# A change to a kernel

A Trainium2 kernel in raw Bass. Each change is traced through the code before it is run; then its result is given, and at the end why.

## The inputs

From the reference program:

~~~python
D_MODEL = 1024
BATCH = 1
SEQ = 256
DEPTH = 2
N_A = DEPTH // 2
N_B = DEPTH - N_A
CONV_W = 3
HEAD_DIM = 64
N_HEADS = D_MODEL // HEAD_DIM
N_KV_HEADS = 4
GROUP = N_HEADS // N_KV_HEADS
WINDOW = 128
BLOCK = 128
ROT_DIM = HEAD_DIM // 4
ROPE_THETA = 500000.0
D_FF = ((8 * D_MODEL // 3 + 255) // 256) * 256
EPS = 1e-6
NEG = -1e30
DEPTH_2 = 1
MLA_HEADS = 8
Q_LORA_RANK = 256
KV_LORA_RANK = 128
QK_NOPE_DIM = 64
QK_ROPE_DIM = 32
V_HEAD_DIM = 64
MLA_SCALE = (QK_NOPE_DIM + QK_ROPE_DIM) ** -0.5
Q_BLOCK = 128
RET_HEADS = 8
RET_HEAD_DIM = 64
RET_CHUNK = 128
D_MIX = MLA_HEADS * V_HEAD_DIM + RET_HEADS * RET_HEAD_DIM
D_FF_2 = 2816
ROPE_THETA_2 = 10000.0
IN_SIZES = (Q_LORA_RANK, KV_LORA_RANK, QK_ROPE_DIM,
            RET_HEADS * RET_HEAD_DIM, RET_HEADS * RET_HEAD_DIM,
            RET_HEADS * RET_HEAD_DIM, RET_HEADS * RET_HEAD_DIM)
D_IN = sum(IN_SIZES)
SPLIT_POINTS = tuple(int(s) for s in np.cumsum(IN_SIZES)[:-1])
_drawn_inputs = setup_inputs
def setup_inputs(seed=0):
    out = dict(first_inputs(seed))
    for name, value in second_inputs(seed + 1).items():
        if name != "x":
            out[name + "_2"] = value
    return out
def setup_inputs(seed=0):
    import zlib
    import numpy as np
    out = dict(_drawn_inputs(seed))
    spreads = {}
    factors = {'b_sinks': 4.022,
     'ffn1_norm_2': 8.0,
     'mix_norm_2': 7.213,
     'q_norm_2': 8.0,
     'kv_norm_2': 8.0,
     'ffn2_norm_2': 23.341}
    for name, (base, spread) in spreads.items():
        noise = np.random.default_rng([zlib.crc32(name.encode()), seed]).standard_normal(out[name].shape)
        drawn = base * np.exp(spread * noise) if base else spread * noise
        out[name] = __import__('jax').numpy.asarray(drawn.astype(out[name].dtype))
    for name, factor in factors.items():
        out[name] = (out[name] * factor).astype(out[name].dtype)
    return out
~~~

## The kernel

This version passes the check below. Parts that the changes do not touch are left out, as marked.

~~~python
import math
from contextlib import ExitStack
import numpy as np
import concourse.bass as bass
from concourse import mybir
F32 = mybir.dt.float32
F32R = mybir.dt.float32r
BF16 = mybir.dt.bfloat16
I32 = mybir.dt.int32
ALU = mybir.AluOpType
ACT = mybir.ActivationFunctionType
AX = mybir.AxisListType
P = 128
D = 1024
KT = D // P
SEQ = 256
EPS = 1e-6
NEG = -1e30
HEADS, KV_HEADS, HD = 16, 4, 64
PAIRS = HEADS // 2
ROT_HALF = 8
MLA_HEADS, NOPE, PE_DIM, QK = 8, 64, 32, 96
Q_RANK, KV_RANK = 256, 128
LATENT = Q_RANK + KV_RANK + PE_DIM
RET_HEADS, RHALF = 8, 32
MLA_SCALE = QK ** -0.5
CHUNK = 1024
RING = 12
RAW = 4
EARLY = 4
class Phase:
    def __init__(self, mixer, index, first_chunk, first_block):
        self.mixer, self.index = mixer, index
        self.nb, self.cols, self.kd = (8, 384, 1) if mixer else (11, 512, 2)
        self.cg = KT * self.cols // CHUNK
        self.first_chunk, self.first_block = first_chunk, first_block
        self.chunks = self.nb * (self.cg + self.kd)
    def g_chunk(self, b):
        return self.first_chunk + b * self.cg + max(b - 1, 0) * self.kd
    def d_chunk(self, b):
        return self.first_chunk + min(b + 2, self.nb) * self.cg + b * self.kd
FIRST = KT * 384 // CHUNK
MIX = Phase(True, 0, -FIRST, 0)
FFN1 = Phase(False, 1, MIX.first_chunk + MIX.chunks, MIX.nb)
B_FIRST = FFN1.first_chunk + FFN1.chunks
B_WO = B_FIRST + 12
FFN2 = Phase(False, 3, B_WO + 8, FFN1.first_block + FFN1.nb)
FFN3 = Phase(False, 4, FFN2.first_chunk + FFN2.chunks, FFN2.first_block + FFN2.nb)
C_FIRST = FFN3.first_chunk + FFN3.chunks
C_X = [C_FIRST, C_FIRST + 4, C_FIRST + 8, C_FIRST + 15, C_FIRST + 19]
C_U = C_FIRST + 12
C_WO = C_X[4] + 4
FFN4 = Phase(False, 6, C_WO + 8, FFN3.first_block + FFN3.nb)
N_CHUNKS = FFN4.first_chunk + FFN4.chunks
B_INDEX, C_INDEX, LAST = 2, 5, 7
POST_NORMS = 4
GAIN = {0: 0, 1: 8, 2: 16, "q": 24, 3: 32, 4: 40, 5: 48, 6: 56}
GAIN_LAT = 64
CONV = 67
FEATS = CONV + 24
C_ID, C_FEATS = 0, 128
C_ROPE = C_FEATS + FEATS
C_MASK = C_ROPE + 32
C_INV = C_MASK + 2 * P
C_REL = C_INV + 32
C_HALF = C_REL + 4 * P
CONSTS = C_HALF + 2
# ... lines 68 to 75 stand in the diff
def heads_of(n):
    a, b = n // 3, n % 3
    return (0, a, 0, 4, 1) if b == 0 else (1, a, 2 * (b - 1), 2, 2)
def exps_until(n, p):
    return 2 * sum(heads_of(i)[3] for i in range(n)) + (p + 1) * heads_of(n)[3]
def columns(n, p):
    t, a, first, count, _ = heads_of(n)
    return slice(8 * a + 4 * p + first, 8 * a + 4 * p + first + count)
def walk_prep(step, t, phase):
    step("turn", t, phase)
    step("parts", t, phase)
def split(step, c):
    step("high", c)
    step("low", c)
def refill(step, freed, n=None):
# ... lines 91 to 130 stand in the diff
    step("D", 1, 0, shift)
    step("T", 1, 1, shift)
# ... lines 133 to 146 stand in the diff
        freed += [*range(g + 2, g + ph.cg), ph.d_chunk(b - 1)]
    else:
        step("R", g + 1, ph.cg - 1, shift)
    step("T", 1, b, shift)
    if b < ph.nb - 2:
        step("R", ph.d_chunk(b - 1), ph.kd, shift)
    step("Y", 1, b, shift)
def walk_last_follower(ph, step, freed):
    b = ph.nb - 1
    g = ph.g_chunk(b)
    early = 0 if ph.mixer else 2
    step("R", g, early, 0)
    step("G", 1, b, 0)
    step("turn", 0, ph.index + 1)
    step("D", 1, b - 1, 0)
    step("parts", 0, ph.index + 1)
    freed += [*range(g + early, g + ph.cg), *range(ph.d_chunk(b - 1), ph.d_chunk(b - 1) + ph.kd)]
    step("T", 1, b, 0)
    if ph.mixer:
        step("Y", 1, b, 0)
    refill(step, freed, 2 if ph.mixer else 3)
def last_product(ph, step, freed):
    step("D", 1, ph.nb - 1, 0)
    step("tail", 1, ph.index)
    freed += range(ph.d_chunk(ph.nb - 1), ph.d_chunk(ph.nb - 1) + ph.kd)
def walk_mixer(ph, step, freed):
    for s in range(ph.nb):
        walk_block_step(ph, s, 0, step, freed)
    step("D", 0, ph.nb - 1, 0)
    step("tail", 0, ph.index)
    step("join", 0, ph.index)
    walk_last_follower(ph, step, freed)
def walk_ffn_step(ph, s, shift, step, freed, open_end=None):
    step("G", 0, s, shift)
    if s == 0:
        if open_end:
            open_end()
            step("T", 0, 0, shift)
            refill(step, freed, 1)
            step("join", 1, ph.index - 1)
            refill(step, freed, 2)
        else:
            walk_prep(step, 1, ph.index)
            step("T", 0, 0, shift)
            refill(step, freed)
        return
    if s == 1 and open_end:
        walk_prep(step, 1, ph.index)
    step("V", 0, s, shift)
    if s >= 2:
        step("T", 1, s - 2, shift)
    step("D", 0, s - 1, shift)
    refill(step, freed)
    walk_ffn_follower(ph, s - 1, shift, step)
def walk_ffn_follower(ph, b, shift, step):
    g, first, last = ph.g_chunk(b), b == 0, b == ph.nb - 1
    early = 2 if first else 3
    step("R", g, early, shift)
    step("G", 1, b, shift)
    if not last:
        step("V", 1, b, shift)
        step("T", 0, b + 1, shift)
    step("R", g + early, ph.cg - early, shift)
    if not first:
        step("D", 1, b - 1, shift)
    if not first and not last:
        step("R", ph.d_chunk(b - 1), ph.kd, shift)
def walk_ffn(eng, ph, step, trips, freed, open_end=None):
# ... lines 215 to 217 left out
    with eng.Fori(0, trips) as turn:
        for s in range(3, 3 + per):
            walk_ffn_step(ph, s, turn, step, freed)
# ... lines 221 to 223 left out
    if ph is FFN4:
        step("T", 1, last - 1, 0)
        walk_ffn_follower(ph, last, 0, step)
        step("T", 1, last, 0)
        step("D", 0, last, 0)
        step("D", 1, last, 0)
        step("finish",)
        return
    step("D", 0, last, 0)
    step("tail", 0, ph.index)
    step("join", 0, ph.index)
    step("T", 1, last - 1, 0)
# ... lines 236 to 318 left out
    for kt in range(3, 6):
# ... lines 320 to 327 left out
    for kt in range(6, 8):
# ... lines 329 to 344 left out
    for kt in range(5, 7):
# ... lines 346 to 428 left out
    refill(step, freed, 1)
    project(4, 1, 3)
    step("decay", 6)
    step("RPV", 0)
    step("RS", 1)
    step("RM", 1)
    step("decay", 7)
    refill(step, freed, 1)
    output(0, 0)
    step("RPV", 1)
    step("RS", 2)
    step("gate", 1)
    step("SQ", 0)
    step("RM", 2)
    refill(step, freed, 1)
    output(0, 1)
    step("MAT", 1)
    step("RPV", 2)
    step("RS", 3)
    step("RM", 3)
    refill(step, freed, 1)
    step("silu",)
    output(0, 2)
    step("VAR", 0)
    step("GNvar", 0)
    step("RPV", 3)
    refill(step, freed, 1)
    step("SQ", 1)
    output(0, 3)
    step("GNout", 0)
    step("VAR", 1)
    step("GNvar", 1)
    output(1, 0)
    step("GNout", 1)
    refill(step, freed, 1)
    output(1, 1)
    step("GT", 0)
    step("RY", 0)
    output(1, 2)
    step("RL", 0)
    step("GT", 1)
    step("RY", 1)
    output(1, 3)
    step("RL", 1)
    refill(step, freed, 4)
    for kt in range(4, 8):
        output(0, kt)
    step("tail", 0, C_INDEX)
    step("join", 0, C_INDEX)
    for kt in range(4, 6):
        output(1, kt)
    refill(step, freed, 1)
    walk_prep(step, 0, C_INDEX + 1)
    for kt in range(6, 8):
        output(1, kt)
    step("tail", 1, C_INDEX)
    step("join", 1, C_INDEX)
    refill(step, freed, 2)
# ... lines 487 to 509 stand in the diff
    def end_of_attention():
        step("O", 1, KT - 1)
        freed.append(B_WO + KT - 1)
        step("tail", 1, B_INDEX)
    walk_ffn(eng, FFN1, lambda *a: step(*a, ph=FFN1), 4, freed, lambda: end_of(MIX))
    walk_attention(lambda *a: step(*a, ph=None), freed, lambda: end_of(FFN1))
    walk_ffn(eng, FFN2, lambda *a: step(*a, ph=FFN2), 4, freed, end_of_attention)
    walk_ffn(eng, FFN3, lambda *a: step(*a, ph=FFN3), 4, freed, lambda: end_of(FFN2))
    walk_latent(lambda *a: step(*a, ph=None), freed, lambda: end_of(FFN3))
    walk_ffn(eng, FFN4, lambda *a: step(*a, ph=FFN4), 3, freed)
def two_pi_parts():
    parts, rest = [], 2 * math.pi
    for _ in range(5):
        unit = 2.0 ** (math.floor(math.log2(rest)) - 6)
        parts.append(math.floor(rest / unit) * unit)
        rest -= parts[-1]
    return parts
def build(nc, x_in, x_turned, stream, consts_in, table_in, pos_in, posts_in, out):
    with ExitStack() as ctx:
        def sem(name):
            return ctx.enter_context(nc.semaphore(name))
        def rows2(name):
            return [sem(f"{name}{t}") for t in range(2)]
        at = [(nc.sbuf_base + 63) // 64 * 64]
        def place(name, shape, dt, offset=None):
            size = int(np.prod(shape[1:])) * (2 if dt == BF16 else 4)
            if offset is None:
                offset = at[0]
                at[0] += (size + 63) // 64 * 64
            assert offset + size <= nc.sbuf_usable_end, (name, offset + size)
            return nc.alloc_sbuf_tensor_at(name, shape, dt, offset=offset)
        raw = place("raw", [P, RAW * CHUNK], F32)
        w_high_at = at[0]
        w_high = place("w_high", [P, RING * CHUNK], F32R)
        w_low = place("w_low", [P, RING * CHUNK], F32R)
        xTh = [place(f"xTh{t}", [P, KT, P], F32R) for t in range(2)]
        xt_at = at[0]
        xTl = [place(f"xTl{t}", [P, KT, P], F32R) for t in range(2)]
        xt = [place(f"xt{t}", [P, D], F32, xt_at + 4 * D * t) for t in range(2)]
        h = [place(f"h{t}", [P, D], F32) for t in range(2)]
        post = place("post", [P, D], F32)
        junk = [place(f"junk{t}", [P, D], BF16) for t in range(2)]
        consts = place("consts", [P, CONSTS], F32)
        table = place("table", [P, TAB], F32)
        stat = place("stat", [P, 64], F32)
        pos_i = place("pos_i", [P, 2], I32)
        trig = place("trig", [P, 8, 64], F32)
        decay_t = place("decay_t", [P, 8, 16], F32)
        mx = [place(f"mx{t}", [P, 16], F32) for t in range(2)]
        negm = [place(f"negm{t}", [P, 16], F32) for t in range(2)]
        lsum = [place(f"lsum{t}", [P, 16], F32) for t in range(2)]
        lrec = [place(f"lrec{t}", [P, 16], F32) for t in range(2)]
        gn = [place(f"gn{i}", [P, 4, 8], F32) for i in range(2)]
        nsink = place("nsink", [P, 16], F32)
        at[0] += (w_high_at - at[0]) % 512
        actT_at = at[0]
        aTh = [place(f"aTh{t}", [P, 2, P], F32R) for t in range(2)]
# ... lines 567 to 570 left out
        hg = [place(f"hg{t}", [P, D], F32) for t in range(2)]
# ... lines 572 to 645 left out
        pD = [ctx.enter_context(nc.psum_tensor(f"pD{t}", [P, D], F32)) for t in range(2)]
# ... lines 647 to 711 left out
        def gate_bank(ph, t, b):
            return pD[t][:, 512:D] if ph.mixer and b == 0 else pG[t][:]
# ... lines 714 to 751 left out
        def _(sp):
            def start(ph):
# ... lines 754 to 761 left out
                sp.dma_start(xt[0][:, 512:D], x_turned[0, :, 512:D]).then_inc(xt_right, 16)
# ... lines 763 to 783 left out
            def low(c, ph):
                load_behind(c, 0)
            def refill(first, n, shift, ph):
                for c in range(first + RING, first + RING + n):
                    if c < N_CHUNKS:
                        load_behind(c, shift)
# ... lines 790 to 798 left out
            steps = dict(start=start, low=low, R=refill, V=V, finish=finish)
            walk(sp, lambda name, *a, ph=None: steps[name](*a, ph) if name in steps else None)
        @block.gpsimd
        def _(pool):
# ... lines 803 to 806 left out
                pool.wait_ge(pool_chain, links[0])
            def start(ph):
                link(pool.memset(half_neg, -0.5))
                link(pool.memset(one_neg, -1.0))
                for i in range(3):
                    pool.memset(cv[i][:, 0:2], 0.0).then_inc(halo_zero, 1)
            def load_tables():
                pool.wait_ge(w_split, TABLES_AFTER)
                pool.dma_start(table[:], table_in).then_inc(tables_loaded, 16)
                pool.dma_start(consts[:, C_ROPE:CONSTS], consts_in[:, C_ROPE:CONSTS]).then_inc(tables_loaded, 16)
                pool.dma_start(pos_i[:], pos_in).then_inc(tables_loaded, 16)
                pool.dma_start(post[:], posts_in[0].partition_broadcast(P)).then_inc(post_loaded, 16)
            def tables():
                pool.wait_ge(tables_loaded, 48)
                link(pool.tensor_copy(pos_f, pos_i[:]))
                for t in range(2):
                    link(pool.tensor_scalar(ang[:, 32 * t:32 * t + 32], inv_freq, pos_f[:, t:t + 1], None, ALU.mult))
                magic = 1.5 * 2.0 ** 23
                for unit in (4096.0, 1.0):
                    link(pool.tensor_scalar(kang, ang, 1.0 / (unit * 2 * math.pi), magic, ALU.mult, ALU.add))
                    link(pool.tensor_scalar(kang, kang, magic, None, ALU.subtract))
                    for part in two_pi_parts():
                        link(pool.tensor_scalar(tang, kang, -part * unit, None, ALU.mult))
                        link(pool.tensor_tensor(ang, ang, tang, ALU.add))
                link(pool.tensor_scalar(cang, ang, math.pi / 2, None, ALU.add))
                link(pool.tensor_scalar(tang, cang, math.pi, -2 * math.pi, ALU.is_gt, ALU.mult))
                link(pool.tensor_tensor(cang, cang, tang, ALU.add))
                link(pool.tensor_scalar(cang, cang, 3.1415925, -3.1415925, ALU.min, ALU.max))
                pool.tensor_scalar(ang, ang, 3.1415925, -3.1415925, ALU.min, ALU.max).then_inc(angles_ready, 1)
                dec = table[:, T_DECAY:T_DECAY + 16]
                link(pool.tensor_scalar(lg_r2, dec, -1.0, 0.0, ALU.mult, ALU.max))
                link(pool.tensor_scalar(lg_ax, dec, 0.0, None, ALU.max))
                pool.tensor_tensor(lg_ax, lg_ax, lg_r2, ALU.add).then_inc(angles_ready, 1)
            def log_decays():
                pool.wait_ge(e_ready, 1)
                link(pool.tensor_scalar(lg_s, lg_e, 2.0, None, ALU.add))
                link(pool.tensor_tensor(lg_s, lg_s, one_neg, ALU.pow))
                link(pool.tensor_tensor(lg_s, lg_s, lg_e, ALU.mult))
                link(pool.tensor_tensor(lg_z, lg_s, lg_s, ALU.mult))
                link(pool.tensor_scalar(lg_p, lg_z, 1.0 / 17, 1.0 / 15, ALU.mult, ALU.add))
                for n in (13, 11, 9, 7, 5, 3, 1):
                    link(pool.tensor_tensor(lg_p, lg_p, lg_z, ALU.mult))
                    link(pool.tensor_scalar(lg_p, lg_p, 1.0 / n, None, ALU.add))
                link(pool.tensor_tensor(lg_p, lg_p, lg_s, ALU.mult))
                link(pool.tensor_scalar(lg_p, lg_p, 2.0, None, ALU.mult))
                link(pool.tensor_tensor(lg_p, lg_p, lg_r2, ALU.add))
                pool.tensor_scalar(lg, lg_p, -1.0, None, ALU.mult).then_inc(lg_ready, 1)
            def low_right(t, high, low, number):
                pool.wait_ge(xh_ready[t], 2 * number + 2)
                pool.tensor_tensor(low[t][:, 4:8, :].rearrange("p k r -> p (k r)"), hg[t][:, 512:1024],
                                   high[t][:, 4:8, :].rearrange("p k r -> p (k r)").bitcast(F32),
                                   ALU.subtract).then_inc(xT_right[t], 1)
            def second(t, ph):
                low_right(t, x2h, x2l, x_number(B_INDEX, 1))
            def root(t, p):
                pool.wait_ge(ss_ready[t], 2 * (p + 1))
                link(pool.tensor_scalar(ms[t], ss[t][:, 0:1], ss[t][:, 1:2], EPS, ALU.add, ALU.add))
# ... lines 864 to 876 stand in the diff
                if k < POST_NORMS:
                    pool.wait_ge(pss_ready[t], 2 * (k + 1))
                    link(pool.tensor_scalar(pms[t], pss[t][:, 0:1], pss[t][:, 1:2], EPS, ALU.add, ALU.add))
                    pool.tensor_tensor(prr[t], pms[t], half_neg[:, 0:1], ALU.pow).then_inc(pr_ready[t], 1)
                    if t == 1:
                        pool.wait_ge(h_ready[0], 2 * (k + 1))
                        pool.wait_ge(h_ready[1], 2 * (k + 1))
                        pool.dma_start(post[:], posts_in[k + 1].partition_broadcast(P)).then_inc(post_loaded, 16)
            def rope(t, part, ph):
                if t == 0 and part == 0:
                    return
                pool.wait_ge(qkv_ready[t], 2 + part)
                n = 8 if part else 12
                qk = qkv[t][:, (1024 if part else 256):(1536 if part else 1024)].rearrange("p (a f) -> p a f", f=HD)
                a, b = qk[:, :, 0:ROT_HALF], qk[:, :, ROT_HALF:2 * ROT_HALF]
                co, si = (rope1[:, t, i, :].unsqueeze(1).broadcast_to([P, n, ROT_HALF]) for i in range(2))
                tmp = [x[:, 0:n, :] for x in rtmp]
                pool.wait_ge(rope_done, 2 * (2 * part + t))
                pool.tensor_tensor(tmp[0], a, co, ALU.mult)
                pool.tensor_tensor(tmp[1], b, si, ALU.mult)
                pool.tensor_tensor(tmp[2], b, co, ALU.mult)
                link(pool.tensor_tensor(tmp[3], a, si, ALU.mult))
                pool.tensor_tensor(a, tmp[0], tmp[1], ALU.subtract).then_inc(rope_done, 1)
                pool.tensor_tensor(b, tmp[2], tmp[3], ALU.add).then_inc(rope_done, 1)
            def S(n, ph):
                for p in range(2):
                    if n == 0:
                        pool.wait_ge(tables_loaded, 48)
                    else:
                        pool.wait_ge(p_ready, exps_until(n - 1, p))
                    _, _, _, count, keys = heads_of(n)
                    pool.tensor_copy(unit(sm, n, p, 1)[:, :, P * keys:P * keys + 1],
                                     table[:, T_SINK:T_SINK + 16][:, columns(n, p)].unsqueeze(2)).then_inc(sink_set, 1)
            def LAT(t, ph):
                pool.wait_ge(lat_ss, 2 * t + 2)
                link(pool.tensor_scalar(lms[t][:, 0:1], lss[t][:, 0:1], 1.0 / Q_RANK, EPS, ALU.mult, ALU.add))
                link(pool.tensor_scalar(lms[t][:, 1:2], lss[t][:, 1:2], 1.0 / KV_RANK, EPS, ALU.mult, ALU.add))
                pool.tensor_tensor(lrr[t], lms[t], half_neg[:, 0:2], ALU.pow).then_inc(lr_ready, 1)
            def VC(t, ph):
                pool.wait_ge(vm_ready, t + 1)
                z = rv[t][:].rearrange("p (a f) -> p a f", f=HD)
                pool.tensor_tensor(z, z, gn[t][:, 0, :].unsqueeze(2).broadcast_to([P, RET_HEADS, HD]), ALU.subtract).then_inc(vc_ready, 1)
            def decay(hd, ph):
                pool.wait_ge(dm_exp, 3 * (hd + 1))
                pool.tensor_tensor(dm[hd][:, P:2 * P], dm[hd][:, P:2 * P], dtmp[hd % 2][:], ALU.mult).then_inc(dm_ready, 1)
            def GNvar(part, ph):
                g = gn[part]
                pool.wait_ge(gn_var, part + 1)
                pool.tensor_tensor(g[:, 3, :], g[:, 2, :], half_neg, ALU.pow).then_inc(gn_r, 1)
            def finish(ph):
                def weighted(t, cols):
                    return pool.tensor_tensor(hg[t][:, cols], h[t][:, cols], post[:, cols], ALU.mult)
                pool.wait_ge(post_loaded, 16 * (POST_NORMS + 1))
                pool.wait_ge(end_m, 1)
                pool.tensor_tensor(rr[0], ms[0], half_neg[:, 0:1], ALU.pow).then_inc(end_r, 1)
                pool.wait_ge(h_ready[1], 2 * FFN4.index + 1)
                weighted(1, slice(0, 512)).then_inc(end_w, 1)
                pool.wait_ge(end_m, 2)
                pool.tensor_tensor(rr[1], ms[1], half_neg[:, 0:1], ALU.pow).then_inc(end_r, 1)
            steps = {f.__name__: f for f in (start, parts, norm, second, finish, tail, rope, S, LAT, VC, decay, GNvar)}
            in_loop = ("G", "D", "T", "Y", "R")
            def step(name, *args, ph=None):
                if name in steps:
                    steps[name](*args, ph)
            walk(NoLoop(), lambda name, *a, ph=None: None if name in in_loop else step(name, *a, ph=ph))
        @block.scalar
        def _(sc):
# ... lines 944 to 952 left out
            def refill(first, n, shift, ph):
                for c in range(first + RING, first + RING + n):
                    if c < N_CHUNKS:
                        split_high(c + shift * RING, c, shift)
# ... lines 957 to 961 left out
            def high(c, ph):
                split_high(c, c, 0)
            def square(t, p, half):
# ... lines 965 to 969 left out
                sc.activation(junk[t][:, cols], h[t][:, cols], ACT.Square, scale=D ** -0.5,
                              accum_out=ss[t][:, half:half + 1]).then_inc(ss_ready[t], 1)
            def high_parts(t, high, n):
                for half in range(2):
                    sc.wait_ge(hg_ready[t], n + half + 1)
                    sc.activation(high[t][:, 4 * half:4 * half + 4, :].rearrange("p k r -> p (k r)"),
                                  hg[t][:, 512 * half:512 * half + 512], ACT.Copy).then_inc(xh_ready[t], 1)
            def norm(t, ph):
                square(t, 0, 0)
                square(t, 0, 1)
            def turn(t, p, ph):
                if p > 0:
                    square(t, p, 0)
            def parts(t, p, ph):
# ... lines 984 to 990 left out
            def finish(ph):
# ... lines 992 to 996 left out
                sc.activation(junk[1][:, third], h[1][:, third], ACT.Square, scale=D ** -0.5,
                              accum_out=ss[1][:, 1:2]).then_inc(ss_ready[1], 1)
                sc.wait_ge(h_ready[1], 2 * (LAST - 1) + 3)
                sc.activation(junk[1][:, fourth], h[1][:, fourth], ACT.Square, scale=D ** -0.5,
# ... lines 1001 to 1009 left out
            def tail(t, k, ph):
                if k < POST_NORMS:
                    for half in range(2):
                        branch_done(sc, t, k, half)
                        cols = slice(512 * half, 512 * half + 512)
                        sc.activation(junk[t][:, cols], pD[t][:, cols], ACT.Square, scale=D ** -0.5,
                                      accum_out=pss[t][:, half:half + 1]).then_inc(pss_ready[t], 1)
            def G(t, b, shift, ph):
# ... lines 1018 to 1020 left out
                elif ph.mixer and b == 0:
# ... lines 1022 to 1026 left out
                sc.activation(gate[t][:], gate_bank(ph, t, b)[:, 0:256], ACT.Copy if ph.mixer else ACT.Silu,
                              scale=rr[t]).then_inc(gate_ready[t], 1)
            def T(t, b, shift, ph):
                if ph.mixer:
# ... lines 1031 to 1042 left out
                else:
                    if t == 1 and b:
                        sc.wait_ge(w_freed, freed_by(ph, b - 1, True) + shift * RING)
                    if turned_by_pe(ph, t, b):
                        sc.wait_ge(actT_psum[t], MIX.nb + network(ph) + 1)
# ... lines 1048 to 1054 left out
            def Y(t, b, shift, ph):
# ... lines 1056 to 1069 left out
            def E(n, ph):
                t, count = heads_of(n)[0], heads_of(n)[3]
                for p in range(2):
# ... lines 1073 to 1076 left out
                    first = columns(n, p).start
                    for x in range(count):
                        sc.activation(unit(pr, n, p, 1)[:, x, :], unit(sm, n, p, 1)[:, x, :], ACT.Exp,
                                      bias=negm[t][:, first + x:first + x + 1],
                                      accum_out=lsum[t][:, first + x:first + x + 1]).then_inc(p_ready, 1)
# ... lines 1082 to 1180 left out
            steps = dict(start=start, exp_table=exp_table, high=high, R=refill, turn=turn, parts=parts, norm=norm, second=second, finish=finish,
                         tail=tail, G=G, T=T, Y=Y, proj=proj, QKT=QKT, E=E, PT=PT, AT=AT, X=X, LAT=LAT, U=U, MT=MT, ME=ME, MPT=MPT, RT=RT, decay=decay, gate=gate_r, silu=silu, MAT=MAT, SQ=SQ, RY=RY)
            walk(sc, lambda name, *a, ph=None: steps[name](*a, ph) if name in steps else None)
        @block.vector
        def _(ve):
# ... lines 1186 to 1195 left out
            def refill(first, n, shift, ph):
                for c in range(first + RING, first + RING + n):
                    if c < N_CHUNKS:
                        split_low(c + shift * RING, c)
# ... lines 1200 to 1205 left out
            def low(c, ph):
# ... lines 1207 to 1215 left out
            def low_left(t, high, low, number):
                ve.wait_ge(xh_ready[t], 2 * number + 1)
                ve.tensor_tensor(low[t][:, 0:4, :].rearrange("p k r -> p (k r)"), hg[t][:, 0:512],
                                 high[t][:, 0:4, :].rearrange("p k r -> p (k r)").bitcast(F32),
                                 ALU.subtract).then_inc(xT_left[t], 1)
            def turn(t, p, ph):
# ... lines 1222 to 1229 left out
            def parts(t, p, ph):
# ... lines 1231 to 1285 left out
            def G(t, b, shift, ph):
                n = ph.first_block + b + 1 + shift * (RING // (ph.cg + ph.kd))
                ve.wait_ge(gate_ready[t], n)
                if ph.mixer:
# ... lines 1290 to 1300 left out
            def T(t, b, shift, ph):
                n = ph.first_block + b + 1 + shift * (RING // (ph.cg + ph.kd))
                if ph.mixer:
# ... lines 1304 to 1317 left out
            def Y(t, b, shift, ph):
# ... lines 1319 to 1458 left out
                ve.tensor_tensor(gated, gated, r, ALU.mult).then_inc(gs_ready, 1)
            def RY(t, ph):
                ve.wait_ge(catT_psum[t], 1)
                ve.wait_ge(ros_ready, 2)
                ve.tensor_tensor(yo[t][:].rearrange("p (i r) -> p i r", i=4), roS[:, :, P * t:P * (t + 1)],
                                 pG[t][:].rearrange("p (i r) -> p i r", i=4), ALU.mult).then_inc(yo_ready, 1)
            def MAT(t, ph):
                ve.wait_ge(cath_ready[t], 1)
                ve.tensor_tensor(xTl[t][:, 0:4, :].rearrange("p k r -> p (k r)"), pD[t][:, 512:1024],
                                 xTh[t][:, 0:4, :].rearrange("p k r -> p (k r)").bitcast(F32), ALU.subtract).then_inc(catT_ready[t], 1)
            def RL(t, ph):
                ve.wait_ge(cath_ready[t], 2)
                ve.tensor_tensor(xTl[t][:, 4:8, :].rearrange("p k r -> p (k r)"), yo[t][:],
                                 xTh[t][:, 4:8, :].rearrange("p k r -> p (k r)").bitcast(F32), ALU.subtract).then_inc(catT_ready[t], 1)
            steps = dict(start=start, low=low, R=refill, turn=turn, parts=parts, second=second, finish=finish, tail=tail, join=join, G=G, V=V, T=T, Y=Y,
                         rope=rope, QKT=QKT, S=S, N=N, AT=AT, LAT=LAT, U=U, RROPE=RROPE, RSUM=RSUM, MT=MT, MS=MS, MN=MN, VC=VC, RT=RT, RM=RM, GNvar=GNvar, GNout=GNout,
                         MAT=MAT, RY=RY, RL=RL)
            walk(ve, lambda name, *a, ph=None: steps[name](*a, ph) if name in steps else None)
        @block.tensor
        def _(pe):
            def three_passes(dst, ah, al, where, n, start, stop):
                hi, lo = w_high[:, where:where + n], w_low[:, where:where + n]
                pe.matmul(dst, ah, hi, start=start, stop=False)
                pe.matmul(dst, ah, lo, start=False, stop=False)
                return pe.matmul(dst, al, hi, start=False, stop=stop)
            def turned(dst, src):
                return pe.transpose(dst, src, ident)
            def start(ph):
                pe.wait_ge(warm_ready, 1)
                for _ in range(WARM_UPS):
                    pe.matmul(pD[1][:, 0:512], warm[:, 0:P], warm[:], start=True, stop=True)
                pe.wait_ge(ident_loaded, 16)
            def first(t, ph):
                for kt in range(KT):
                    if kt % 4 == 0:
                        pe.wait_ge(hg_ready[t], kt // 4 + 1)
                    if t == 0:
                        for i in range((kt * MIX.cols + CHUNK - 1) // CHUNK, ((kt + 1) * MIX.cols - 1) // CHUNK + 1):
                            pe.wait_ge(first_loaded[i], 16)
                    mm = pe.matmul(gate_bank(MIX, t, 0)[:, 0:MIX.cols], hg[t][:, kt * P:(kt + 1) * P],
                                   first_w[:, kt * MIX.cols:(kt + 1) * MIX.cols], start=kt == 0, stop=kt == KT - 1)
                mm.then_inc(first_done1 if t else g_done0, 1)
            def turn(t, p, ph):
                if p == 0:
                    return
                for kt in range(KT):
                    if kt % 4 == 0:
                        pe.wait_ge(h_ready[t], 2 * (p - 1) + kt // 4 + 1)
                    mm = turned((pG, pT)[kt // 4][t][:, kt % 4 * P:(kt % 4 + 1) * P], h[t][:, kt * P:(kt + 1) * P])
                    if kt % 4 == 3:
                        mm.then_inc(hT_psum[t], 1)
            def G(t, b, shift, ph):
                if ph.mixer and b == 0:
                    return
                c0 = ph.g_chunk(b)
                have = 0
                if b and not ph.mixer:
                    pe.wait_ge(act_ready[t], ph.first_block + b + shift * (RING // (ph.cg + ph.kd)))
# ... lines 1517 to 1524 stand in the diff
                    mm = three_passes(pG[t][:, 0:ph.cols], xTh[t][:, kt, :], xTl[t][:, kt, :], slot(c0 + kt * ph.cols // CHUNK) + kt * ph.cols % CHUNK, ph.cols,
                                      kt == 0, kt == KT - 1)
                    have = need
                    if t == 1 and (kt + 1) * ph.cols // CHUNK > kt * ph.cols // CHUNK:
                        mm.then_inc(w_freed, 1)
                    if t == 0 and kt == KT - 1:
                        mm.then_inc(g_done0, 1)
            def turn_gated(t, b, ph):
                pe.wait_ge(act_ready[t], ph.first_block + b + 1)
                turned(pT[t][:, 0:P], gate[t][:, 0:P])
# ... lines 1535 to 1541 stand in the diff
                    turned(pT[t][:, 0:P], act[t][:, 0:P])
                    turned(pT[t][:, P:2 * P], act[t][:, P:2 * P]).then_inc(actT_psum[t], 1)
            def Dn(t, b, shift, ph):
                n = ph.first_block + b + 1 + shift * (RING // (ph.cg + ph.kd))
                pe.wait_ge(aT_ready[t], n)
                last = b == ph.nb - 1
                order = [(k, half) for k in range(ph.kd) for half in range(2)]
                if last:
                    order.sort(key=lambda x: x[1])
                ends = ph is FFN4 and last and t == 1
                for k, half in order[:2] if ends else order:
                    c = ph.d_chunk(b) + k
                    if t == 0 and (half == 0 or not last):
                        pe.wait_ge(w_split, c + 1 + shift * RING)
                    mm = three_passes(pD[t][:, 512 * half:512 * half + 512], aTh[t][:, k, :], aTl[t][:, k, :],
                                      slot(c) + 512 * half, 512, b == 0 and k == 0, last and k == ph.kd - 1)
                    if t == 1 and half == 1:
                        mm.then_inc(w_freed, 1)
                    elif last and k == ph.kd - 1:
                        mm.then_inc(d_done0 if half else d_half[t], 1)
                for quarter in (2, 3) if ends else ():
                    dst = pT[0][:, 0:256] if quarter == 3 else pD[1][:, 512:768]
                    for k in range(ph.kd):
                        mm = three_passes(dst, aTh[t][:, k, :], aTl[t][:, k, :], slot(ph.d_chunk(b) + k) + 256 * quarter, 256,
                                          quarter == 3 and k == 0, k == ph.kd - 1)
                        if quarter == 3:
                            mm.then_inc(w_freed, 1)
                        elif k == ph.kd - 1:
                            mm.then_inc(d_quarter, 1)
            def proj(j, t, c, ph):
                dst = pG[t][:] if j == 2 else pD[t][:, 512 * j:512 * j + 512]
                high, low = (x2h, x2l) if j else (xTh, xTl)
                if c % 2 == 0:
                    x_made(pe, t, x_number(B_INDEX, 1 if j else 0), (c // 2,))
                if j == 2 and c == 0:
                    x_made(pe, t, x_number(B_INDEX, 1))
                w = B_FIRST + 4 * j + c
                if t == 0:
                    pe.wait_ge(w_split, w + 1)
                for i in range(2):
                    kt = 2 * c + i
                    mm = three_passes(dst, high[t][:, kt, :], low[t][:, kt, :], slot(w) + 512 * i, 512, kt == 0, kt == KT - 1)
                if t == 1:
                    mm.then_inc(w_freed, 1)
                elif c == 3:
                    mm.then_inc(q_done0, 1)
            def QKT(t, part, ph):
                pe.wait_ge(rope_done, 2 * (2 * part + t + 1))
                if part == 0:
                    for i in range(2):
                        mm = turned(pD[t][:, P * i:P * (i + 1)], qkv[t][:, 256 + P * i:256 + P * (i + 1)])
                    mm.then_inc(qkT_psum[t], 1)
                for i in range(4):
                    first = 512 + 512 * part + P * i
                    mm = turned((pG[t][:] if part else pD[t][:, 512:1024])[:, i * P:(i + 1) * P], qkv[t][:, first:first + P])
                mm.then_inc(qkT_psum[t], 1)
            def S(n, ph):
                t, a, first, count, keys = heads_of(n)
# ... lines 1600 to 1608 left out
                for x in range(count):
                    for p in range(2):
                        part = slice(HD * p, HD * p + HD)
                        mm = pe.matmul(pT[p][:, P * keys * x:P * keys * (x + 1)], qT[t][part, 4 * a + first + x, :],
# ... lines 1613 to 1626 left out
            def PV(n, ph):
                t, a, first, count, keys = heads_of(n)
                turned_copied(n)
                for kt in range(keys):
                    for p in range(2):
                        kv = 2 * a + p
                        mm = pe.matmul(pv_bank(t, a)[HD * p:HD * p + HD, P * first:P * (first + count)],
# ... lines 1634 to 1766 left out
            def VAR(part, ph):
# ... lines 1768 to 1772 left out
                for i in range(2):
                    for t in range(2):
                        first = 8 * part + 4 * t + 2 * i
                        mm = pe.matmul(pT[0][:, first:first + 2], sq[part][:, SEQ * i + P * t:SEQ * i + P * (t + 1)], half_mean,
# ... lines 1777 to 1792 left out
            steps = dict(start=start, turn=turn, first=first, G=G, D=Dn, T=T, proj=proj, QKT=QKT, S=S, PT=PT, PV=PV, O=O, X=X, LAT=LAT_,
                         U=U, MT=MT, MS=MS, MPT=MPT, MPV=MPV, RT=RT, RS=RS, RPV=RPV, VAR=VAR, GT=GT, Oc=Oc)
            walk(pe, lambda name, *a, ph=None: steps[name](*a, ph) if name in steps else None)
class NoLoop:
    def Fori(self, first, last):
        return ExitStack()
def weight_chunks(w):
    parts = []
# ... lines 1801 to 1805 left out
    def blocks(ph, inputs, output):
        found = {}
        wide = ph.cols // len(inputs)
        for b in range(ph.nb):
# ... lines 1810 to 1812 left out
            for k in range(ph.kd):
                q = np.arange(P)
                rows = P * b + q if ph.mixer else 2 * P * b + 64 * (q % 4) + 32 * k + q // 4
                found[ph.d_chunk(b) + k] = output[rows]
        parts.extend(found[c] for c in sorted(found))
    a_in = w["a_w_in"][0]
    blocks(MIX, [a_in[:, D * i:D * (i + 1)] for i in range(3)], w["a_w_out"][0])
# ... lines 1820 to 1825 left out
    parts.extend(sliced(np.concatenate([kv[:, 256:], kv[:, :256]], axis=1)))
    order = [head_at(i, p) for i in range(PAIRS) for p in range(2)]
    q = w["b_w_q"][0].reshape(D, HEADS, HD)[:, order, :].reshape(D, D)
    for j in range(2):
        parts.extend(sliced(q[:, 512 * j:512 * j + 512]))
    parts.extend(w["b_w_o"][0].reshape(HEADS, HD, D)[order].reshape(KT, P, D))
# ... lines 1832 to 1834 left out
    parts.extend(sliced(w_in[:, 0:LATENT], 512 - LATENT))
    uq, ukv = w["w_uq_2"][0], w["w_ukv_2"][0].reshape(KV_RANK, MLA_HEADS, 2, HD)
    pad = np.zeros((P, CHUNK - uq.shape[1]), uq.dtype)
    for i in range(4):
        if i == 2:
            parts.extend(np.concatenate([uq[P * k:P * (k + 1)], pad], axis=1) for k in range(2))
            parts.append(ukv.transpose(0, 2, 1, 3).reshape(P, CHUNK))
        parts.extend(sliced(w_in[:, LATENT + 512 * i:LATENT + 512 * (i + 1)]))
    parts.extend(w["w_o_2"][0].reshape(KT, P, D))
    blocks(FFN4, [w["ffn2_w_gate_2"][0], w["ffn2_w_up_2"][0]], w["ffn2_w_down_2"][0])
    return np.ascontiguousarray(np.stack(parts))
# ... lines 1846 to 1864 left out
def kernel(**inputs):
# ... lines 1866 to 1868 left out
    def by_feature(g):
        return np.asarray(g).reshape(-1, P).T
# ... lines 1871 to 1875 left out
    arrays = {
        "x": np.ascontiguousarray(w["x"][0]),
        "x_turned": np.ascontiguousarray(w["x"][0].reshape(2, P, KT, P).transpose(0, 3, 2, 1).reshape(2, P, D)),
# ... lines 1879 to 1881 left out
        "positions": np.ascontiguousarray(w["positions_2"].reshape(2, P).T),
# ... lines 1883 to 1887 left out
    out = nc.dram_tensor("out", (SEQ, D), F32, kind="ExternalOutput").ap()
    build(nc, *args, out)
    result = run_bass_kernel_spmd(nc, [{f"in_{k}": a for k, a in arrays.items()}], core_ids=[0])
    return result.results[0]["out"].reshape(1, SEQ, D)
~~~

## The check

Each version is built for the chip and then run in the instruction-level simulator with its race detector on. The run must end, and the outputs must be finite and agree with the reference within bounds. A version can fail by a data race, a semaphore race, a deadlock, NaN or inf, wrong values, a read of memory that it has not written, or a refusal by the build. The simulator fills memory that was never written with NaN and refuses most reads of bytes that still belong to an earlier tile.

## Change 1, to the kernel above

~~~diff
--- before.py
+++ after.py
@@ -68,8 +68,7 @@
 T_SINK, T_DECAY, TAB = 0, 16, 32
 def head_at(i, p):
     return (2 * (i // 4) + p) * 4 + i % 4
-FILL = {("Y10", 2): 8, ("T", 2): 9}
-TURN_IN_PRODUCT = 2
+TURN_IN_PRODUCT = (2, 3)
 TABLES_AFTER = 24
 WARM_UPS = 11
 SETS = 6
@@ -91,40 +90,56 @@
     for _ in range(len(freed) if n is None else min(n, len(freed))):
         step("R", freed.pop(0), 1, 0)
 def walk_block_step(ph, s, shift, step, freed):
-    def fill(name):
-        if (name, s) in FILL:
-            split(step, FILL[name, s])
-    if s == 1:
-        walk_second_block(step)
+    if s < 3:
+        (walk_first_block, walk_second_block, walk_third_block)[s](lambda *a: step(*a))
+        if s == 2:
+            walk_second_follower(ph, shift, step, freed)
         return
-    if s:
-        step("G", 0, s, shift)
-    if s == 2:
-        step("T", 1, 0, shift)
-        fill("Y10")
-        step("Y", 1, 0, shift)
-    if s >= 1:
-        step("D", 0, s - 1, shift)
-    if s:
-        step("T", 0, s, shift)
-    refill(step, freed)
-    fill("T")
-    if s:
-        step("Y", 0, s, shift)
-    if s >= 1:
-        walk_follower(ph, s - 1, shift, step, freed)
+    step("G", 0, s, shift)
+    step("D", 0, s - 1, shift)
+    step("T", 0, s, shift)
+    refill(step, freed, 2 if s == 3 else None)
+    step("Y", 0, s, shift)
+    walk_follower(ph, s - 1, shift, step, freed)
+def walk_first_block(step):
+    step("turn", 0, 0)
+    step("first", 0)
+    step("parts", 0, 0)
+    step("turn", 1, 0)
+    step("first", 1)
+    split(step, 0)
+    step("norm", 0)
+    split(step, 1)
+    step("G", 0, 0, 0)
+    split(step, 2)
+    step("high", 3)
+    step("T", 0, 0, 0)
+    step("low", 3)
+    step("high", 4)
+    step("Y", 0, 0, 0)
+    step("low", 4)
+    step("high", 5)
 def walk_second_block(step):
     step("G", 0, 1, 0)
     step("low", 5)
     split(step, 6)
     step("D", 0, 0, 0)
     step("T", 0, 1, 0)
-    step("norm", 1)
     step("high", 7)
     step("Y", 0, 1, 0)
-    step("G", 1, 0, 0)
     step("low", 7)
     step("parts", 1, MIX.index)
+def walk_third_block(step):
+    step("G", 0, 2, 0)
+    step("norm", 1)
+    step("D", 0, 1, 0)
+    step("T", 0, 2, 0)
+    step("G", 1, 0, 0)
+    split(step, 8)
+    step("Y", 0, 2, 0)
+    step("T", 1, 0, 0)
+    split(step, 9)
+    step("Y", 1, 0, 0)
 def walk_second_follower(ph, shift, step, freed):
     step("G", 1, 1, shift)
     split(step, 10)
@@ -133,14 +148,18 @@
     split(step, 11)
     step("Y", 1, 1, shift)
     freed += [ph.g_chunk(1) + i for i in range(ph.cg)] + [ph.d_chunk(0)]
-    refill(step, freed, 2)
+    refill(step, freed, 1)
 def walk_follower(ph, b, shift, step, freed):
     if b == 1:
         walk_second_follower(ph, shift, step, freed)
         return
     g = ph.g_chunk(b)
-    step("R", g, 1, shift)
+    if b > 2:
+        step("R", g, 1, shift)
     step("G", 1, b, shift)
+    if b == 2:
+        refill(step, freed)
+        step("R", g, 1, shift)
     step("D", 1, b - 1, shift)
     if b == ph.nb - 2:
         step("R", g + 1, 1, shift)
@@ -487,23 +506,6 @@
 def walk(eng, step):
     freed = []
     step("start",)
-    step("turn", 0, 0)
-    step("first", 0)
-    step("parts", 0, 0)
-    step("turn", 1, 0)
-    step("first", 1)
-    split(step, 0)
-    step("norm", 0)
-    split(step, 1)
-    step("G", 0, 0, 0, ph=MIX)
-    split(step, 2)
-    step("high", 3)
-    step("T", 0, 0, 0, ph=MIX)
-    step("low", 3)
-    step("high", 4)
-    step("Y", 0, 0, 0, ph=MIX)
-    step("low", 4)
-    step("high", 5)
     walk_mixer(MIX, lambda *a: step(*a, ph=MIX), freed)
     def end_of(ph):
         last_product(ph, lambda *a: step(*a, ph=ph), freed)
@@ -864,13 +866,13 @@
                 pool.tensor_tensor(rr[t], ms[t], half_neg[:, 0:1], ALU.pow).then_inc(r_ready[t], 1)
             def norm(t, ph):
                 root(t, 0)
+                if t == 1:
+                    load_tables()
+                    tables()
             def parts(t, p, ph):
                 low_right(t, xTh, xTl, x_number(p))
                 if p > 0:
                     root(t, p)
-                if t == 1 and p == 0:
-                    load_tables()
-                    tables()
                 if t == 1 and p == B_INDEX + 1:
                     log_decays()
             def tail(t, k, ph):
@@ -1517,8 +1519,8 @@
                 for kt in range(KT):
                     if b == (1 if ph.mixer else 0) and kt % 4 == 0:
                         x_made(pe, t, x_number(ph.index), (kt // 4,))
-                    if ph.mixer and b == 1 and t == 0 and kt == TURN_IN_PRODUCT:
-                        turn_gated(0, 0, ph)
+                    if ph.mixer and b == 1 and kt == TURN_IN_PRODUCT[t]:
+                        turn_gated(t, 0, ph)
                     need = ((kt + 1) * ph.cols - 1) // CHUNK + 1
                     if need > have and t == 0:
                         pe.wait_ge(w_split, c0 + need + shift * RING)
@@ -1535,7 +1537,7 @@
                 turned(pT[t][:, P:2 * P], act[t][:, 0:P]).then_inc(actT_psum[t], 1)
             def T(t, b, shift, ph):
                 if ph.mixer:
-                    if t or b:
+                    if b:
                         turn_gated(t, b, ph)
                 elif turned_by_pe(ph, t, b):
                     pe.wait_ge(act_ready[t], ph.first_block + b + 1)
~~~

### Trace

1. Diff hunks in order.
 - `FILL` is dropped and `TURN_IN_PRODUCT` becomes `(2, 3)`.
 - `walk_block_step` sends s = 0, 1, 2 to three functions. s = 2 then calls `walk_second_follower`. `refill` takes 2 at s = 3.
 - `walk_first_block` holds the opening list that stood in `walk`.
 - The second block loses `norm 1` and `G 1 0`. The third block holds them, with T(0,2) ahead of T(1,0).
 - `walk_second_follower` refills 1 instead of 2. `walk_follower` at b = 2 puts its refills after `G 1 2`.
 - Pool: `load_tables(); tables()` move from `parts` to `norm`.
 - PE: the turn for (1,0) moves into G(1,1) at kt = 3, touching gate[1], act[1], pT[1], `act_ready[1]` and `actT_psum[1]`. `T` skips b = 0.

2. Opening list. The sequence in `walk_first_block` matches the deleted one: turn, first, parts, turn, first, split 0, norm, split 1, G, split 2, high 3, T, low 3, high 4, Y, low 4, high 5. `walk_mixer` now supplies ph=MIX to `turn`, `first`, `parts`, `norm`, `high` and `low`. The printed functions take `ph` and do not read it in these steps, except to hand it on. `lambda *a: step(*a)` calls the lambda that adds ph=MIX. The old s = 0 step refilled from an empty list, so nothing is lost.

3. Chunk numbers. FIRST = 8*384/1024 = 3, cg = 3, kd = 1, first_chunk = -3.
 - g_chunk(1) = 0, g_chunk(2) = 4, g_chunk(3) = 8, g_chunk(4) = 12.
 - d_chunk(0..3) = 3, 7, 11, 15.
 - `w_split` is waited as c + 1, so the splits must run in order. First block: 0 to 4 and high 5. Second: low 5, 6, 7. Third: 8, 9. Follower: 10, 11. Every chunk appears once, in order, on both splitting engines.

4. Refills. The follower sets freed = [0,1,2,3] and refills 0, giving chunk 12. At s = 3 `refill(step, freed, 2)` takes 1 and 2, giving 13 and 14, and leaves [3]. `walk_follower(b=2)` skips the first `R`, runs G(1,2), takes 3 (chunk 15), then `R g` with g = 4 (chunk 16), then 5 and 6, and later d_chunk(1) = 7. At s = 4 the list is empty and the usual form holds. Is any chunk needed sooner? PE G(0,4) wants 12 to 14 and D(0,3) wants 15, both in step 4, after the refills of step 3. No gap.

5. Could a refill wait on a PE release that itself waits for the refill? Slots 0 to 2 are released by PE G(1,1), slot 3 by D(1,0), slot 4 by G(1,2). PE order is G(0,2), D(0,1), T(0,2), G(1,1), D(1,0), T(1,1), G(0,3), D(0,2), T(0,3), G(1,2). G(0,3) needs chunk 10 and D(0,2) chunk 11, both split in the follower. G(1,2) has no `w_split` wait, because that stands under `t == 0`. The refills of 3 and 4 come after slots released by PE work that needs at most chunk 11. No cycle arises.

6. The new turn. PE G(1,1) at kt = 3 runs `turn_gated(1, 0, ph)`, which waits `act_ready[1]` >= 1. Chain backwards: vector G(1,0) waits `gate_ready[1]`. Scalar G(1,0) scales by rr[1], so it needs pool `root(1, 0)`, which waits `ss_ready[1]` >= 2 from scalar `norm(1)`. That now follows scalar `parts(1)`. Pool runs `parts(1)` first, waiting `xh_ready[1]` >= 2 from scalar `parts(1)`, then `norm(1)`. The orders agree on both engines.

7. Does anything ahead of scalar or vector G(1,0) need PE past kt = 3? Ahead stand G(0,2) and T(0,2), served by PE G(0,2) and T(0,2), both before G(1,1). PE D(0,1) needs `aT_ready[0]` >= 2 from Y(0,1) and chunk 7, in the second block. Then scalar T(1,0) and vector T(1,0) need `actT_psum[1]`. Ahead of them are split 8 and Y(0,2), neither needing G(1,1). PE D(1,0) waits `aT_ready[1]` from Y(1,0), before which come T(1,0) and split 9. Scalar and vector G(1,1) stand after Y(1,0). No circular wait.

8. The turn's memory. The transpose writes pT[1] while the group in pG[1] is open. These are separate tensors, so the Trainium skill's clearing over a bank × quadrant stays outside pG[1]. gate[1] and act[1] are next written by G(1,1), after PE has finished G(1,1). The next writer of pT[1], PE T(1,1), waits `act_ready[1]` >= 2, given by vector G(1,1), after vector Y(1,0). Scalar's G(1,1) feeds that and follows scalar T(1,0). Ordered.

9. pD[1][:, 512:D] holds `first(1)` for longer. Its next writer is D(1,0), which waits `aT_ready[1]` >= 1, a product of the same data read by G(1,0). D(0,1) writes pD[0] only. Closed.

10. cv buffers. T(0,2) now precedes T(1,0), so blocks 0, 1 and 2 are live together. Pool's `start` zeroes `cv[i][:, 0:2]` for i in range(3). Three buffers each with a zero halo fit rotation by block, both row halves in one buffer. A rotation per (t, b) would lose the zeros. The indexing lines 1031 to 1042 are left out, so this is the thin spot. Three live blocks fit three buffers.

11. Reuse by T(0,3): PE T(0,3) follows D(1,0), which waited for Y(1,0), and scalar and vector T follow `actT_psum[0]`. So block 0's last read is over.

12. aTh[0]: Y(0,2) overwrites it after D(0,1). PE T(0,2) still follows D(0,1), so the `actT_psum[0]` increment comes behind that product. For t = 1, D(1,0) still precedes T(1,1). Y(1,0) is the first writer of aTh[1]. G(1,0) between T(0,2) and Y(0,2) touches gate[1] and act[1], not the t = 0 pair.

13. Pool tables. Old order: root(1), low_right(1), tables. New: low_right(1), root(1), tables. The wait `w_split >= 24` still stands after both, and before pool `tail(0,0)`. Splitting through chunk 23 needs r_ready[1] and xT_right[1], both already issued. No block.

14. `parts(1)` before `norm(1)`: xTl[1] overlays xt[1], while the squares read h[1] and write junk[1] and ss. Untouched by `parts`. hg[1] is only read. The hidden waits in `square` concern lines not printed and moved later, not earlier.

15. Weighing. Counts, chunk order and cross-engine chains all close on printed lines. The riskiest new access is T(0,2) filling its cv buffer while block 0 is still unread for t = 1, closed by the three buffers of pool's `start` and by D(1,0)'s `aT_ready` wait ahead of T(0,3). The remaining doubt is the unseen indexing of cv. The forecast is a pass.

Verdict before the run: it passes the check (chance of passing: 86 in 100).

### Result

The version passed the check.

## Why change 1 passed

A near version deadlocked:

~~~text
DeadlockException: Deadlock detected!
simulate(): machine quiescent with 62 timeline(s) still parked — deadlock:
  core 0 I-1194: parked on SemWait { wait: SyncWait { sync_type: semaphore, id: 109, ant_name: Some("w_split"), wait_mode: sem_ge_imm, wait_value: Some(24), wait_reg: None }, receive_overhead_ns: 8 }
  core 0 I-1599: parked on SemWait { wait: SyncWait { sync_type: semaphore, id: 136, ant_name: Some("r_ready1"), wait_mode: sem_ge_imm, wait_value: Some(1), wait_reg: None }, receive_overhead_ns: 8 }
[cut]
~~~

From that version to this one:

~~~diff
--- before.py
+++ after.py
@@ -867,11 +867,11 @@
             def norm(t, ph):
                 root(t, 0)
+                if t == 1:
+                    load_tables()
+                    tables()
             def parts(t, p, ph):
                 low_right(t, xTh, xTl, x_number(p))
                 if p > 0:
                     root(t, p)
-                if t == 1 and p == 0:
-                    load_tables()
-                    tables()
                 if t == 1 and p == B_INDEX + 1:
                     log_decays()
~~~

The easiest place to break was the Pool order. Change 1 moves `step("norm", 1)` behind `step("parts", 1, MIX.index)`. Pool's `root(1, 0)`, the only source of the first `r_ready[1]` increment, therefore follows Pool `parts(1, 0)`.

`load_tables` begins with `pool.wait_ge(w_split, TABLES_AFTER)`, which is 24, meaning chunks 0 to 23 split. At that point the walk has split only chunks 0 to 7.

In the near version the call still stood in `parts`. Pool would wait for 24 before running `root(1, 0)`. Mixer block 0 of row half 1 (`G` in `walk_third_block`) needs `rr[1]`, and its engine meets that step before split 8, so 24 never comes.

The message names both waits: I-1194 on `w_split` at 24, likely Pool, and I-1599 on `r_ready1` at 1, likely the scalar engine in `G(1, 0)`. That function's wait line is not printed, but `scale=rr[t]` is.

The passing version puts `load_tables()` and `tables()` after `root(t, 0)` in `norm`, so `r_ready[1]` is incremented before Pool blocks. Before the change, `norm 1` preceded `parts 1`, and that order protected the same lines in `parts`. The rule, that each engine meets its waits in program order, comes from the code and the message.

On a chip. No chip run of this version is shown, and a pass in the simulator leaves that open.

The trace in hindsight. The forecast was right. Step 13 decided it: it gives the new Pool order as low_right(1), root(1), tables, and notes that splitting through chunk 23 needs `r_ready[1]`, already issued. Step 6 supplies the chain from `G(1,0)` to `root(1, 0)`. Step 10 rests on left-out lines for the cv indexing, and its three-buffer fit is a guess. Step 14 rests on unseen waits in `square`, and step 7 partly on unseen lines of the scalar and vector steps. The pass settles those doubts for the simulator only. Step 15 names the cv buffers as the riskiest access, whereas the near version shows the thin spot was the table load against `root`.

To carry over. When a step that produces a semaphore is moved behind another step on the same engine, list every wait in that other step. Check that none needs progress, here 24 split chunks, that itself depends on the moved increment.
